# A change to a kernel

A Trainium2 kernel in raw Bass. Each change is traced through the code before it is run; then its result is given, and at the end why.

## The inputs

From the reference program:

~~~python
D_MODEL = 1024
BATCH = 1
SEQ = 1024
DEPTH = 1
DEC_BATCH = 8
DEC_SEQ = 8
PAST_LEN = 8192
PAGE_SIZE = 128
W_LRU = D_MODEL
LRU_BLOCKS = 8
LRU_BW = W_LRU // LRU_BLOCKS
CONV_W = 4
RG_C = 8.0
GLA_HEADS = 4
GLA_DK = (D_MODEL // 2) // GLA_HEADS
GLA_DV = D_MODEL // GLA_HEADS
GATE_RANK = 16
GATE_NORM = 16.0
CHUNK = 64
IN_SIZES = [W_LRU, W_LRU, GLA_HEADS * GLA_DK, GLA_HEADS * GLA_DK,
            GLA_HEADS * GLA_DV, GLA_HEADS * GLA_DV, GATE_RANK, 2 * D_MODEL]
N_IN = sum(IN_SIZES)
IN_SPLITS = [int(s) for s in np.cumsum(IN_SIZES)[:-1]]
EPS = 1e-6
kernel_name = "hawk_gla_parallel_gated_step"
_drawn_inputs = setup_inputs
def setup_inputs(seed: int = 0) -> dict:
    key = jax.random.key(seed)
    ks = jax.random.split(key, 24)
    nrm = lambda k_, shape, s: jax.random.normal(k_, shape, jnp.float32) * s
    u = jax.random.uniform(ks[9], (DEPTH, W_LRU), jnp.float32, 0.9, 0.999)
    s = u ** (1.0 / RG_C)
    lam = jnp.log(s) - jnp.log1p(-s)
    return {
        "x_prompt": nrm(ks[0], (BATCH, SEQ, D_MODEL), 1.0),
        "x_sample": nrm(ks[1], (DEC_BATCH, DEC_SEQ, D_MODEL), 1.0),
        "state_lru_h": nrm(ks[2], (DEPTH, DEC_BATCH, W_LRU), 0.5),
        "state_lru_conv": nrm(ks[3], (DEPTH, DEC_BATCH, CONV_W - 1, W_LRU), 1.0),
        "state_gla": nrm(ks[4], (DEPTH, DEC_BATCH, GLA_HEADS, GLA_DK, GLA_DV), 0.5),
        "norm_g": 1.0 + nrm(ks[5], (DEPTH, D_MODEL), 0.01),
        "w_in": nrm(ks[6], (DEPTH, D_MODEL, N_IN), D_MODEL ** -0.5),
        "conv_w": nrm(ks[7], (DEPTH, CONV_W, W_LRU), CONV_W ** -0.5),
        "conv_b": nrm(ks[8], (DEPTH, W_LRU), 0.01),
        "w_r": nrm(ks[10], (DEPTH, LRU_BLOCKS, LRU_BW, LRU_BW), LRU_BW ** -0.5),
        "b_r": nrm(ks[11], (DEPTH, W_LRU), 0.01),
        "w_i": nrm(ks[12], (DEPTH, LRU_BLOCKS, LRU_BW, LRU_BW), LRU_BW ** -0.5),
        "b_i": nrm(ks[13], (DEPTH, W_LRU), 0.01),
        "lam": lam,
        "w_a2": nrm(ks[14], (DEPTH, GATE_RANK, GLA_HEADS * GLA_DK), GATE_RANK ** -0.5),
        "b_a": nrm(ks[15], (DEPTH, GLA_HEADS * GLA_DK), 0.01),
        "gla_norm_g": 1.0 + nrm(ks[16], (DEPTH, GLA_HEADS * GLA_DV), 0.01),
        "w_lru_o": nrm(ks[17], (DEPTH, W_LRU, D_MODEL), W_LRU ** -0.5),
        "w_gla_o": nrm(ks[18], (DEPTH, GLA_HEADS * GLA_DV, D_MODEL), (GLA_HEADS * GLA_DV) ** -0.5),
        "b_merge": nrm(ks[19], (DEPTH, 2 * D_MODEL), 0.01),
        "w_out": nrm(ks[20], (DEPTH, D_MODEL, D_MODEL), D_MODEL ** -0.5),
        "final_norm_g": 1.0 + nrm(ks[21], (D_MODEL,), 0.01),
    }
def setup_inputs(seed=0):
    import zlib
    import numpy as np
    out = dict(_drawn_inputs(seed))
    spreads = {}
    factors = {'norm_g': 3.746,
     'b_r': 38.698,
     'b_i': 26.418,
     'b_a': 24.294,
     'gla_norm_g': 46.607,
     'b_merge': 28.717,
     'final_norm_g': 30.141,
     'conv_b': 3.263}
    for name, (base, spread) in spreads.items():
        noise = np.random.default_rng([zlib.crc32(name.encode()), seed]).standard_normal(out[name].shape)
        drawn = base * np.exp(spread * noise) if base else spread * noise
        out[name] = __import__('jax').numpy.asarray(drawn.astype(out[name].dtype))
    for name, factor in factors.items():
        out[name] = (out[name] * factor).astype(out[name].dtype)
    return out
~~~

## The kernel

This version passes the check below. Parts that the changes do not touch are left out, as marked.

~~~python
import concourse.bass as bass
from concourse import mybir
from contextlib import ExitStack
F32 = mybir.dt.float32
F32R = mybir.dt.float32r
BF16 = mybir.dt.bfloat16
U32 = mybir.dt.uint32
U16 = mybir.dt.uint16
ALU = mybir.AluOpType
ACT = mybir.ActivationFunctionType
P = 128
D = 1024
KT = D // P
SEQ = 1024
NSEQ, SLEN = 8, 8
STOK = NSEQ * SLEN
NTOK = SEQ + STOK
PIECE = 364
PIECES = 3
TOK = PIECE * PIECES
CONV = 4
HIST = CONV - 1
# ... lines 23 to 28 left out
NCHUNK = SEQ // CHUNK
TTILES = NCHUNK + 1
# ... lines 31 to 36 left out
COL_X, COL_Z, COL_Q, COL_K, COL_V, COL_ZG = 0, D, 2 * D, 2 * D + 512, 3 * D, 4 * D
COL_A = 5 * D
COL_GA = COL_A + RANK
COL_GB = COL_GA + D
N_IN = COL_GB + D
R_CONVW, R_CONVB, R_BR, R_BI, R_LAM, R_GN, R_BM, R_BA = 0, 4, 5, 6, 7, 8, 9, 11
R_H0, R_CS = 12, 20
NROW = R_CS + NSEQ * HIST
# ... lines 45 to 66 left out
def build(nc, t, out):
    ctx = ExitStack()
    with ctx:
        base = -(-nc.sbuf_base // 32) * 32
        def at(name, shape, dt, offset):
            return nc.alloc_sbuf_tensor_at(name, shape, dt, offset=base + offset)
        TILE = TOK * 4
# ... lines 74 to 80 left out
        xn = at("xn", [P, 2, KT, TOK], F32R, o_xn)
        raw = at("raw", [P, 2, KT, P], F32, o_raw)
        whi = at("whi", [P, 2, KT, P], F32R, o_hi)
        wlo = at("wlo", [P, 2, KT, P], F32R, o_lo)
        keep = at("keep", [P, KT, TOK], F32, o_keep)
        a = [o_const]
        def take(name, shape, dt, size):
            h = at(name, shape, dt, a[0])
            a[0] += -(-size // 32) * 32
            return h
        ident = take("ident", [P, P], F32, P * 4)
        vec = take("vec", [P, KT, NROW], F32, KT * NROW * 4)
# ... lines 93 to 95 left out
        rstd = take("rstd", [P, 32], F32, 128)
        o_glaconst = a[0]
        ones = take("ones", [P, P], F32, P * 4)
        notfirst = take("notfirst", [P, TOK], BF16, TOK * 2)
# ... lines 100 to 105 left out
        alo = take("alo", [3 * A2, TOK], F32R, TILE)
        tails = at("tails", [P, KT, NTAIL], F32, o_alo)
        o_last = o_alo + -(-(PIECES - 1) * PIECE * 4 // 32) * 32
        aw = at("aw", [P, KT, A2], F32R, o_last)
        araw = at("araw", [P, KT, RANK], F32, o_alo + KT * NTAIL * 4)
        assert KT * NTAIL * 4 + KT * RANK * 4 <= o_last - o_alo and o_last + KT * A2 * 4 <= o_alo + TILE
        o_work = a[0]
        w = [o_work]
        def work(name, shape, dt, size):
            h = at(name, shape, dt, w[0])
# ... lines 116 to 118 left out
        xc = work("xc", [P, TOK], F32, TILE)
        late = at("late", [P, 2, TOK], F32, w[0])
        xcs = work("xcs", [P, 2, TOK], F32R, 2 * TILE)
        tr = work("tr", [P, TOK], F32, TILE)
        ti = work("ti", [P, TOK], F32, TILE)
        dec = work("dec", [P, TOK], F32, TILE)
        wt = work("wt", [P, TOK], F32, TILE)
        tz = work("tz", [P, TOK], F32, TILE)
        sz = work("sz", [P, TOK], F32, TILE)
        hh = work("hh", [P, TOK], F32, TILE)
        fix = work("fix", [P, NSEQ], F32, NSEQ * 4)
        graw = work("graw", [P, 2, P], F32, 2 * P * 4)
        ghi = work("ghi", [P, 2, P], F32R, 2 * P * 4)
        glo = work("glo", [P, 2, P], F32R, 2 * P * 4)
        xt = at("xt", [P, TTILES, D], F32, o_work)
# ... lines 134 to 139 stand in the diff
        qb = work("qb", [P, TOK], F32, TILE)
        kb = work("kb", [P, TOK], F32, TILE)
        gb = work("gb", [P, TOK], F32, TILE)
        skey = at("skey", [P, P], F32R, w[0])
        svhi = at("svhi", [P, DV], F32R, w[0] + P * 4)
        svlo = at("svlo", [P, DV], F32R, w[0] + (P + DV) * 4)
        dd = work("dd", [P, TOK], F32, TILE)
        qk = work("qk", [P, 2, TOK], F32, 2 * TILE)
        qks = work("qks", [P, len(SLEVELS), STOK], F32, len(SLEVELS) * STOK * 4)
        vT = work("vT", [P, TOK], F32, TILE)
        vv = work("vv", [P, TTILES, DV], F32, TTILES * DV * 4)
        att = work("att", [P, TTILES, P], F32, TTILES * P * 4)
        skeys = at("skeys", [P, NSEQ, P], F32R, w[0])
        kt = work("kt", [P, TOK], F32, TILE)
        kT = work("kT", [P, TTILES, P], F32, TTILES * P * 4)
# ... lines 155 to 157 left out
        assert w[0] <= nc.sbuf_usable_end - base and o_work + 2 * KT * TILE <= nc.sbuf_usable_end - base
        assert NTAIL * KT * 4 <= TILE
        oo = [gb, kb]
        inv = qk[:, 1, :]
        ring = [dd, kt]
        wos = at("wos", [P, 2, KT, D], F32R, o_xn)
        woraw = at("woraw", [P, D], F32, o_xn + 2 * KT * D * 4)
        mal = at("mal", [P, 2, NTOK], F32, o_glaconst)
        assert o_glaconst + 2 * NTOK * 4 <= o_work
        w[0] = o_work
        ms = (whi, wlo)
        xr = work("xr", [P, 2, D], F32, 2 * D * 4)
        yy = work("yy", [P, 2, D], F32, 2 * D * 4)
        fng = work("fng", [P, D], F32, D * 4)
        junk1 = work("junk1", [P, D], F32, D * 4)
        ylo = work("ylo", [STOK, D], F32, D * 4)
# ... lines 174 to 179 stand in the diff
            return ps[:, b + j, 0:columns(j).stop - columns(j).start]
        def slot3(b):
            return ps[:, b:b + PIECES, 0:PIECE]
        def p3(ap):
            return ap.rearrange("p (a b) -> p a b", a=PIECES)
        scratch = nc.dram_tensor("branch_a", (KT, P, TOK), F32, kind="Internal").ap()
# ... lines 186 to 192 stand in the diff
            "r_done", "i_done", "r_tanh", "i_tanh", "a_ok", "t_ok", "i_x", "a_sq", "w_ok", "m_ok", "u_ok",
            "fix_step", "h_ok", "hz_ok", "h_tail", "tails_T", "tails_ok", "tails_out",
            "act_hi", "act_lo", "ga_done", "ma_ok", "ma_out",
            "dve_passed", "pe_passed", "sp_passed", "act_passed",
            "alo_in", "alo_hi", "alo_lo", "alo_mm", "alo_first", "alo_ok", "wa2_in", "wa2_hi", "wa2_lo", "att_zero", "c_full", "c_act", "c_dve",
            "g_abs", "g_exp", "g_ln", "g_ok", "b_ok", "q_ok", "k_ok", "lev_d", "lev_e", "lev_qk", "vT_ok",
            "kt_d", "kt_e", "kt_ok", "qb_e", "qb_ok", "dlast_ok", "st_ok", "ktm_ok", "att_step", "st0_in", "st_out", "st0_out",
            "smp_hi", "smp_lo", "smask_ok", "o_sq", "sq_sum", "n_rstd", "zg_tanh", "zg_silu", "o_norm", "og0_ok", "og1_ok",
            "gb_tanh0", "gb_tanh1", "wo_in", "wo_hi", "wo_lo", "mal_in0", "mal_in1", "yb_part", "merged0", "merged1",
            "fng_in", "m_hi", "m_lo", "y_mm", "y_res", "y_sq", "y_rms", "y_rstd", "y_ok", "y_out0", "y_out1",
            "ylo_ok", "ylo_add", "yh_mm", "yh_res", "yh_sq", "yh_sum", "yh_rms",
        )}
        s_x = [sem(f"x_in{n}") for n in range(4)]
        s_raw = [sem(f"raw_in{n}") for n in range(2)]
        s_xr = [sem(f"xr_in{n}") for n in range(2)]
# ... lines 208 to 229 left out
        w_in = t["w_in"][0].rearrange("(k p) n -> p k n", p=P)
# ... lines 231 to 239 left out
        SAMPLE, LAST = 1, TTILES - 1
        def store_y(sp, n):
            dst, r0, nr = y_rows[ORDER[n]]
            if n == LAST:
                for e in range(2):
                    sp.wait_ge(s["y_ok"], n + 1 + e)
                    sp.dma_start(dst[r0:r0 + nr, e * 512:(e + 1) * 512], yy[0:nr, n % 2, e * 512:(e + 1) * 512]).then_inc(y_out[n % 2], 16)
                return
            sp.wait_ge(s["y_ok"], n + 1)
            sp.dma_start(dst[r0:r0 + nr, :], yy[0:nr, n % 2, :]).then_inc(y_out[n % 2], 16)
        block = ctx.enter_context(nc.Block())
        @block.sync
        def _(sp):
            def load_x(n):
                src, r0, nr = x_rows[n]
# ... lines 255 to 263 stand in the diff
            row(R_CONVW, t["conv_w"][0])
            for r, name in ((R_CONVB, "conv_b"), (R_BR, "b_r"), (R_BI, "b_i"), (R_LAM, "lam"), (R_GN, "gla_norm_g"), (R_BA, "b_a")):
                row(r, t[name])
            row(R_BM, t["b_merge"].rearrange("o (r d) -> (o r) d", r=2))
            row(R_H0, t["state_lru_h"][0])
# ... lines 269 to 275 stand in the diff
            def load(n, slot, src):
                sp.wait_ge(s["lo_ok"], n - 1)
                sp.sem_inc(s["sp_passed"], 1)
                sp.dma_start(raw[:, slot], src).then_inc(s_raw[slot], 16)
            def load_gates(i):
                sp.dma_start(graw[:, 0], t["w_r"][0][i]).then_inc(s["g_in"], 16)
                sp.dma_start(graw[:, 1], t["w_i"][0][i]).then_inc(s["g_in"], 16)
            sp.wait_ge(s["x_T"], TTILES)
            load_gates(0)
            sp.dma_start(araw[:, :, :], w_in[:, :, COL_A:COL_A + RANK]).then_inc(s["alo_in"], 16)
            with sp.Fori(1, KT) as i:
                load(2 * i, 0, w_in[:, :, bass.ds(i * P + COL_X, P)])
                load(2 * i + 1, 1, w_in[:, :, bass.ds(i * P + COL_Z, P)])
                sp.wait_ge(s["g_lo"], i)
                load_gates(i)
            for i in range(2):
                load(N_MIXA + i, i, w_in[:, :, COL_GA + i * P:COL_GA + (i + 1) * P])
            with sp.Fori(0, KT - 2) as i:
                load(2 * i + N_MIXA + 2, 0, w_in[:, :, bass.ds(i * P + (COL_GA + 2 * P), P)])
# ... lines 295 to 297 left out
            with sp.Fori(0, HEADS) as h:
                for j, (col, step) in enumerate(((COL_Q, P), (COL_K, P), (COL_V, DV), (COL_V + P, DV), (COL_ZG, DV), (COL_ZG + P, DV))):
                    load(6 * h + (N_GLA + j), (N_GLA + j) % 2, w_in[:, :, bass.ds(h * step + col, P)])
# ... lines 301 to 305 left out
            with sp.Fori(0, KT // 2) as i:
                for j in range(2):
                    load(2 * i + (N_GB + j), (N_GB + j) % 2, w_in[:, :, bass.ds(i * 2 * P + (COL_GB + j * P), P)])
            sp.wait_ge(s["ma_out"], 16 * KT)
            with sp.Fori(0, KT // 2) as i:
                for j in range(2):
# ... lines 312 to 316 left out
                    sp.dma_start(mal[:, j, :], scratch[2 * i + j][:, 0:NTOK]).then_inc(mal_in[j], 16)
            sp.wait_ge(s["job_done"], N_YB + KT)
            sp.dma_start(fng[:, :], t["final_norm_g"].rearrange("(o d) -> o d", o=1).to_broadcast([P, D])).then_inc(s["fng_in"], 16)
            for n in range(TTILES):
# ... lines 321 to 326 left out
            store_y(sp, TTILES - 1)
# ... lines 328 to 331 left out
        def _(pool):
            n = [0]
            def step(ins):
                n[0] += 1
                ins.then_inc(s["pool_step"], 1)
                pool.wait_ge(s["pool_step"], n[0])
            for name in STARTS_AT_ONE:
                pool.sem_inc(s[name], 1)
            step(pool.memset(ident[:, :], 0.0))
            pool.affine_select(out=ident[:, :], in_=ident[:, :], compare_op=ALU.not_equal, fill=1.0, base=0,
                               pattern=[[-1, P]], channel_multiplier=1).then_inc(s["ident_ok"], 1)
            def lo(i, c):
                pool.wait_ge(s["hi_ok"], 2 * i + (c + 1))
                pool.tensor_tensor(wlo[:, c % 2], raw[:, c % 2], whi[:, c % 2].bitcast(F32), ALU.subtract).then_inc(s["lo_ok"], 1)
# ... lines 346 to 368 left out
            step(pool.memset(notfirst[:, SEQ:NTOK].rearrange("p (n c) -> p n c", c=SLEN)[:, :, 0:1], 0.0))
            pool.memset(notfirst[:, NTOK:TOK], 0.0).then_inc(s["masks_ok"], 1)
            lo(1, 1)
            with pool.Fori(2, (N_YB + KT) // 2) as i:
                lo(i, 0)
                lo(i, 1)
        @block.tensor
        def _(pe):
            def split_product(dst, wh, wl, mh, ml, first, last):
                pe.matmul(dst, wh, mh, start=first, stop=False)
                pe.matmul(dst, wh, ml, start=False, stop=False)
                return pe.matmul(dst, wl, mh, start=False, stop=last)
            def piece(c, b, mov, j, ks=range(KT)):
                for k in ks:
                    cols = columns(j)
# ... lines 384 to 389 stand in the diff
                    ins = piece(c, b, mov, j)
                ins.then_inc(s["job_done"], 1)
            def x_transpose(n):
                nr = x_rows[n][2]
                pair = ps[:, bankX[n % 2], :]
                pe.wait_ge(s["x_scaled"], n + 1)
                if n >= 2:
                    pe.wait_ge(s["x_lo"], n - 1)
                for k in range(KT):
                    ins = pe.transpose(pair[:, k // 4, (k % 4) * P:(k % 4) * P + nr], xt[0:nr, n, k * P:(k + 1) * P],
                                       ident[0:nr, 0:nr])
                ins.then_inc(s["x_T"], 1)
# ... lines 402 to 432 stand in the diff
            pe.wait_ge(s["pad_ok"], 2)
            pe.wait_ge(s["vec_ok"], 1)
            piece(0, bankA, xn, 2).then_inc(s["job_done"], 1)
            piece(1, bankB, xn, 2).then_inc(s["job_done"], 1)
            def gate_pair(i, evacuated, gates):
                pe.wait_ge(s["xc_lo"], i + 1)
                pe.wait_ge(s["g_lo"], i + 1)
                for g in gates:
                    b = (bankA, bankB)[g]
                    if g == 0:
                        pe.wait_ge(s["x_evac"], evacuated)
                        pe.wait_ge(s["r_tanh"], i + ONE)
                    else:
                        pe.wait_ge(s["z_silu"], i + (ONE + 1))
                    for j in range(PIECES):
                        cols = columns(j)
                        ins = split_product(part_of(b, j), ghi[:, g, :], glo[:, g, :], xcs[:, 0, cols], xcs[:, 1, cols],
                                            True, True)
                    ins.then_inc(s["r_done"] if g == 0 else s["i_done"], 1)
            with pe.Fori(0, KT - 1) as i:
                pe.wait_ge(s["x_evac"], i + 1)
                pe.wait_ge(s["r_tanh"], i + ONE)
                job(i, N_LRU + 2, bankA, xn)
                gate_pair(i, i + 2, (1, 0))
                pe.wait_ge(s["i_tanh"], i + (ONE + 1))
                job(i, N_LRU + 3, bankB, xn)
            gate_pair(KT - 1, KT, (0, 1))
            pe.wait_ge(s["r_tanh"], KT + ONE)
            job(0, N_MIXA, bankA, xn)
            pe.wait_ge(s["i_tanh"], KT + ONE)
            job(0, N_MIXA + 1, bankB, xn)
            pe.wait_ge(s["ga_done"], 1)
            job(0, N_MIXA + 2, bankA, xn)
            pe.wait_ge(s["ga_done"], 2)
            with pe.Fori(0, KT - 3) as i:
                pe.wait_ge(s["ma_ok"], i + ONE)
                pe.wait_ge(s["lo_ok"], 2 * i + (N_MIXA + 4))
                for k in range(KT):
                    pe.wait_ge(s["act_lo"], k + 1)
                    piece(N_MIXA + 3, bankB, act_s, 0, range(k, k + 1))
                piece(N_MIXA + 3, bankB, act_s, 1)
                piece(N_MIXA + 3, bankB, act_s, 2).then_inc(s["job_done"], 1)
                pe.wait_ge(s["ga_done"], i + 3)
                job(i, N_MIXA + 4, bankA, xn)
# ... lines 477 to 483 left out
            for k in range(KT):
                ins = pe.transpose(ps[0:NTAIL, 6 + k // 4, (k % 4) * P:(k % 4 + 1) * P], tails[:, k, :], ident[:, :])
# ... lines 486 to 488 left out
            for j in range(PIECES):
                for k in range(KT):
                    for r in range(2):
                        ins = pe.matmul(ps[0:2 * RANK, bankA + j, 0:PIECE], aw[:, k, :], xn[:, r, k, j * PIECE:(j + 1) * PIECE],
                                        start=(k == 0 and r == 0), stop=(k == KT - 1 and r == 1))
                ins.then_inc(s["alo_mm"], 1)
            pe.wait_ge(s["masks_ok"], 1)
            pe.wait_ge(s["alo_ok"], 2)
            pe.wait_ge(s["lo_ok"], N_GLA + 1)
            piece(N_GLA, bankA, xn, 0)
            piece(N_GLA, bankA, xn, 1)
            pe.wait_ge(s["alo_ok"], PIECES)
            piece(N_GLA, bankA, xn, 2).then_inc(s["job_done"], 1)
            pe.wait_ge(s["tails_ok"], 2)
            pe.wait_ge(s["ma_ok"], KT + ONE)
            with pe.Fori(0, HEADS) as h:
# ... lines 505 to 507 left out
                def gate(j):
                    def emit(b):
                        return pe.matmul(ps[:, b, 0:PIECE], wa2[:, :], alo[:, j * PIECE:(j + 1) * PIECE], start=True, stop=True)
                    c_step(f"g{j}", emit)
                def diagonal(n):
                    def emit(b):
                        for c in range(4):
                            cols = slice((4 * n + c) * P, (4 * n + c + 1) * P)
                            ins = pe.matmul(ps[:, b, c * P:(c + 1) * P], kb[:, cols], qb[:, cols], start=True, stop=True)
# ... lines 517 to 526 left out
                def turn(n):
                    def emit(b):
                        for i in range(2):
                            ins = pe.transpose(ps[:, b, i * P:(i + 1) * P], att[:, 4 * n + 2 * i + 1, :], ident[:, :])
                        return ins
                    c_step(f"att{n}", emit)
                def sample_levels(b):
                    for l, m in enumerate(SLEVELS):
                        pe.matmul(ps[0:STOK, b, 32 * l:32 * l + 32], qks[:, l, :], half(qks[:, l, :], m, 1), start=True, stop=True)
                    return pe.matmul(ps[0:STOK, b, 128:128 + STOK], kb[:, SEQ:NTOK], qb[:, SEQ:NTOK], start=True, stop=True)
                def transposes(prefix, src, groups):
                    for name in groups:
                        g = "abc".index(name)
                        def emit(b):
                            if g == 2:
                                pe.sem_inc(s["pe_passed"], 1)
                            for n in range(4 * g, min(4 * g + 4, TTILES)):
                                nr = P if n < NCHUNK else STOK
                                ins = pe.transpose(ps[0:nr, b, (n % 4) * P:(n % 4 + 1) * P], src[:, n * P:n * P + nr], ident[:, :])
# ... lines 546 to 563 left out
                def part(c, b, j, ks=range(KT)):
                    ins = piece(N_GLA + c, b, xn, j, ks)
# ... lines 566 to 589 left out
                def mean_square(j):
                    def emit(b):
                        return pe.matmul(ps[:, b, 0:PIECE], ones[:, :], qk[:, 0, j * PIECE:(j + 1) * PIECE], start=True, stop=True)
                    c_step(f"nrm{j}", emit)
                def start_job(c):
                    pe.wait_ge(s["lo_ok"], 6 * h + (N_GLA + c + 1))
# ... lines 596 to 682 left out
            job(0, N_GB + 1, bankB, xn)
            with pe.Fori(1, KT // 2) as i:
                for j, b in ((0, bankA), (1, bankB)):
                    pe.wait_ge(gb_tanh[j], i + ONE)
                    job(i, N_GB + j, b, xn)
# ... lines 688 to 695 left out
            def out_part(slot, e, ks):
                b = (bankA, bankB)[slot]
                for k in ks:
                    ins = split_product(ps[:, b + e, :], ms[0][:, slot, k, :], ms[1][:, slot, k, :],
# ... lines 700 to 719 left out
            out_part(0, 1, (KT - 1,)).then_inc(s["y_mm"], 1)
            pe.wait_ge(merged[1], KT // 2 + ONE)
            sample_tile()
            with pe.Fori(1, NCHUNK // 2) as i:
                for slot in range(2):
                    pe.wait_ge(s["y_res"], 2 * i + (slot - 1))
                    out_tile(2 * i + slot, slot)
            pe.wait_ge(s["y_res"], NCHUNK - 1)
            pe.wait_ge(s["m_lo"], LAST + 2)
            for e in range(2):
                out_part(0, e, range(KT)).then_inc(s["yh_mm"], 1)
        @block.scalar
        def _(act):
            def hi(i, c):
                act.wait_ge(s_raw[c % 2], 16 * i + 16 * (c // 2 + 1))
# ... lines 735 to 741 stand in the diff
                nr = x_rows[n][2]
                act.wait_ge(s_x[n % 4], 16 * (n // 4 + 1))
                act.activation(junk0[0:nr, :], xt[0:nr, n, :], ACT.Square, accum_out=ssum[0:nr, n:n + 1]).then_inc(s["x_sq"], 1)
                act.wait_ge(s["x_sq"], n + 1)
                act.wait_ge(s["eps_ok"], 1)
                act.activation(rstd[0:nr, n:n + 1], ssum[0:nr, n:n + 1], ACT.Sqrt, scale=1.0 / D, bias=ssum[0:nr, 31:32]).then_inc(s["x_rms"], 1)
            def x_hi(n):
                nr = x_rows[n][2]
                act.wait_ge(s["x_T"], n + 1)
                act.activation(xn[:, 0, :, n * P:n * P + nr].rearrange("p (a c) n -> p a c n", a=2),
                               ps[:, bankX[n % 2], :].rearrange("p a (c n) -> p a c n", n=P)[:, :, :, 0:nr],
# ... lines 753 to 765 stand in the diff
            act.wait_ge(s["tiny_ok"], 1)
            act.activation(tiny[:, 0, :], tiny[:, 0, :], ACT.Exp, scale=-1.0).then_inc(s["tiny_ok"], 1)
            act.wait_ge(s["x_T"], TTILES)
            act.wait_ge(s["x_lo"], TTILES)
            def evacuate_x(i):
                act.wait_ge(s["x_tail"], i + ONE)
                act.activation(xbuf[:, HIST:HIST + 2 * PIECE].rearrange("p (a b) -> p a b", a=2), ps[:, bankA:bankA + 2, 0:PIECE], ACT.Copy)
                act.activation(xbuf[:, HIST + 2 * PIECE:XS], ps[:, bankA + 2, 0:SEQ - 2 * PIECE], ACT.Copy)
                act.activation(xbuf[:, XS:XW].rearrange("p (q n) -> p q n", q=NSEQ)[:, :, HIST:HIST + SLEN],
                               ps[:, bankA + 2, SEQ - 2 * PIECE:NTOK - 2 * PIECE].rearrange("p (q n) -> p q n", q=NSEQ),
                               ACT.Copy).then_inc(s["x_evac"], 1)
            def gate_hi(i):
                act.wait_ge(s["g_in"], 32 * (i + 1))
                act.activation(ghi[:, :, :], graw[:, :, :], ACT.Copy).then_inc(s["g_hi"], 1)
            def conv_hi(i):
                act.wait_ge(s["conv_step"], 8 * (i + 1))
                act.activation(xcs[:, 0, :], xc[:, :], ACT.Copy).then_inc(s["xc_hi"], 1)
# ... lines 783 to 786 left out
            def i_gate_tanh(i, dst):
                act.wait_ge(s["dvec_ok"], 1)
# ... lines 789 to 804 left out
            hi(0, 2)
# ... lines 806 to 808 left out
            hi(0, 3)
            conv_hi(0)
            def act_step(i):
# ... lines 812 to 815 left out
                hi(i, 4)
# ... lines 817 to 819 left out
            with act.Fori(0, KT - 2) as i:
# ... lines 821 to 823 left out
                hi(i, 5)
# ... lines 825 to 828 left out
            hi(KT - 2, 5)
# ... lines 830 to 833 left out
            act.activation(aw[:, :, 0:RANK], araw[:, :, :], ACT.Copy).then_inc(s["alo_hi"], 1)
            hi(0, N_MIXA + 2)
# ... lines 836 to 844 left out
            for k in range(3):
                act.activation(act_s[:, 0, k, :], keep[:, k, :], ACT.Copy).then_inc(s["act_hi"], 1)
            act.wait_ge(s["act_lo"], 1)
            gate_a(0, bankA, N_MIXA + 1)
            with act.Fori(3, KT) as i:
                act.activation(act_s[:, 0, i, :], keep[:, i, :], ACT.Copy).then_inc(s["act_hi"], 1)
            act.wait_ge(s["act_lo"], 3)
            gate_a(1, bankB, N_MIXA + 2)
            hi(0, N_MIXA + 3)
            gate_a(2, bankA, N_MIXA + 3)
            hi(0, N_MIXA + 4)
            act.wait_ge(s["act_lo"], KT)
            with act.Fori(0, KT - 3) as i:
                hi(i, N_MIXA + 5)
                store_a(i)
                gate_a(i + 3, bankA, 2 * i + (N_MIXA + 5))
                hi(i, N_MIXA + 6)
            hi(0, N_MIXA + 2 * KT - 1)
            store_a(KT - 3)
            hi(0, N_MIXA + 2 * KT)
            store_a(KT - 2)
            hi(0, N_MIXA + 2 * KT + 1)
            store_a(KT - 1)
            act.wait_ge(s["tails_T"], 1)
            for j in range(PIECES):
                act.wait_ge(s["alo_mm"], j + 1)
                for r in (0, 2):
                    ins = act.activation(alo[r * A2:(r + 1) * A2, j * PIECE:(j + 1) * PIECE], ps[0:A2, bankA + j, 0:PIECE], ACT.Copy)
                ins.then_inc(s["alo_first"], 1)
            act.wait_ge(s["ma_out"], 16 * KT)
            for n in range(2):
                act.activation(trow[:, n * 512:(n + 1) * 512], ps[0:NTAIL, 6 + n, :], ACT.Copy).then_inc(s["tails_ok"], 1)
# ... lines 877 to 880 left out
            def wa2_high(h):
                act.wait_ge(s["wa2_in"], 96 * h + 96)
                act.activation(wa2[:, :], wa2_raw[:, :], ACT.Copy).then_inc(s["wa2_hi"], 1)
            def act_head(h, last):
# ... lines 885 to 888 left out
                def token_tiles(prefix, dst, groups):
                    for name in groups:
                        g = "abc".index(name)
                        full(prefix + name)
                        if g < 2:
                            act.activation(dst(4 * g, 4, P), ps[:, bank(prefix + name), :].rearrange("p (c n) -> p c n", n=P),
                                           ACT.Copy).then_inc(s["c_act"], 1)
                        else:
                            act.activation(dst(8, 1, STOK), ps[0:STOK, bank(prefix + name), 0:P].rearrange("p (c n) -> p c n", n=P),
                                           ACT.Copy).then_inc(s["c_act"], 1)
                def level_exp(l):
                    m = LEVELS[l]
                    n = SEQ if m > SLEVELS[0] else NTOK
# ... lines 902 to 907 left out
                act.activation(p3(qb[:, :]), slot3(bankA), ACT.Copy, scale=float(DK) ** -0.5).then_inc(s["q_ok"], 1)
                hi(3 * h, N_GLA + 2)
                act.wait_ge(s["og0_ok"], h + ONE)
                for j in range(PIECES):
                    full(f"g{j}")
                    act.sem_inc(s["act_passed"], 1)
                    act.activation(gb[:, j * PIECE:(j + 1) * PIECE], ps[:, bank(f"g{j}"), 0:PIECE], ACT.Identity,
# ... lines 915 to 923 left out
                act.activation(p3(kb[:, :]), slot3(bankB), ACT.Copy).then_inc(s["k_ok"], 1)
                level_exp(0)
                level_exp(1)
                hi(3 * h, N_GLA + 3)
# ... lines 928 to 931 left out
                act.activation(p3(vT[:, :]), slot3(bankA), ACT.Copy).then_inc(s["vT_ok"], 1)
                hi(3 * h, N_GLA + 4)
# ... lines 934 to 943 left out
                act.activation(p3(vT[:, :]), slot3(bankB), ACT.Copy).then_inc(s["vT_ok"], 1)
                hi(3 * h, N_GLA + 5)
                token_tiles("vt1", value1, "a")
                act.activation(dlast[:, 0:NCHUNK], gb[:, CHUNK - 1:SEQ:CHUNK], ACT.Exp, scale=1.0 / GATE_NORM)
                act.activation(dlast[:, NCHUNK:NCHUNK + NSEQ], gb[:, SEQ + SLEN - 1:NTOK:SLEN], ACT.Exp, scale=1.0 / GATE_NORM).then_inc(s["dlast_ok"], 1)
                act.wait_ge(s["kt_d"], h + 1)
                act.activation(kt[:, 0:NTOK], kt[:, 0:NTOK], ACT.Exp, scale=1.0 / GATE_NORM).then_inc(s["kt_e"], 1)
# ... lines 951 to 955 left out
                hi(3 * h, N_GLA + 6)
                token_tiles("kT", key, "abc")
                for n in range(2):
                    full(f"att{n}")
                    act.activation(att[:, 4 * n + 1:4 * n + 4:2, :], ps[:, bank(f"att{n}"), 0:2 * P].rearrange("p (c n) -> p c n", n=P),
                                   ACT.Copy).then_inc(s["c_act"], 1)
                act.wait_ge(s["qb_ok"], h + 1)
                act.wait_ge(*emptied(h, "kTc"))
                act.activation(skey[0:STOK, :], kT[0:STOK, NCHUNK, :], ACT.Copy)
                for r in range(2):
                    ins = act.activation(svhi[r * STOK:(r + 1) * STOK, :], vv[0:STOK, NCHUNK, :], ACT.Copy)
# ... lines 967 to 970 left out
                for g in range(2):
                    for d in range(VH):
                        full(f"O{g}{d}")
                        act.activation(oo[d][:, g * 512:(g + 1) * 512], ps[:, bank(f"O{g}{d}"), :], ACT.Copy).then_inc(s["c_act"], 1)
                def squares(cols):
                    for d in range(VH):
                        act.activation(qk[:, d, cols], oo[d][:, cols], ACT.Square).then_inc(s["o_sq"], 1)
                act.wait_ge(*emptied(h, "O11"))
                squares(slice(0, SEQ))
                hi(3 * h, N_GLA + 7)
                full("Os")
                act.activation(oo[0][:, SEQ:NTOK], ps[:, bank("Os"), 0:STOK], ACT.Copy)
                act.activation(oo[1][:, SEQ:NTOK], ps[:, bank("Os"), STOK:2 * STOK], ACT.Copy).then_inc(s["c_act"], 1)
                act.wait_ge(*emptied(h, "Os"))
                squares(slice(SEQ, TOK))
# ... lines 986 to 988 left out
                for j in range(PIECES):
                    full(f"nrm{j}")
                    act.activation(inv[:, j * PIECE:(j + 1) * PIECE], ps[:, bank(f"nrm{j}"), 0:PIECE], ACT.Ln,
# ... lines 992 to 1004 left out
            def gated_hi(i):
                act.activation(act_s[:, 0, i, :], keep[:, i, :], ACT.Copy).then_inc(s["act_hi"], 1)
            def gate_b(i, j):
# ... lines 1008 to 1011 left out
                hi(i, N_GB + j + 2)
# ... lines 1013 to 1021 left out
            def w_out_hi(i, j):
                act.wait_ge(s["wo_in"], 32 * i + 16 * (j + 1))
                act.activation(wos[:, 0, 2 * i + j, :], woraw[:, :], ACT.Copy).then_inc(s["wo_hi"], 1)
            with act.Fori(0, KT // 2 - 1) as i:
                for j in range(2):
                    w_out_hi(i, j)
                    act.wait_ge(s["job_done"], 2 * i + (N_YB + j + 1))
                    hi(i, N_YB + j + 2)
            for j in range(2):
                w_out_hi(KT // 2 - 1, j)
            def merged_hi(n):
# ... lines 1033 to 1035 left out
                ins = act.activation(ms[0][:, n % 2, :, 0:nr], keep[:, :, r0:r0 + nr], ACT.Copy)
                if n == SAMPLE:
                    ins = act.activation(ms[1][:, n % 2, :, 0:nr], keep[:, :, r0:r0 + nr], ACT.Copy)
# ... lines 1039 to 1042 left out
            act.activation(ms[0][:, 0, 0:KT - 1, :], keep[:, 0:KT - 1, 0:P], ACT.Copy).then_inc(s["m_hi"], 1)
            act.wait_ge(s["job_done"], N_YB + KT)
            act.wait_ge(merged[1], KT // 2 + ONE)
            act.activation(ms[0][:, 0, KT - 1, :], keep[:, KT - 1, 0:P], ACT.Copy).then_inc(s["m_hi"], 1)
            for n in range(LAST):
                nr = x_rows[ORDER[n]][2]
                merged_hi(n + 1)
                if n == SAMPLE:
                    act.wait_ge(s["y_mm"], n + 1)
                    act.activation(ylo[:, :].rearrange("p (a b) -> p a b", a=2), ps[STOK:P, bankB:bankB + 2, :], ACT.Copy,
                                   scale=0.25).then_inc(s["ylo_ok"], 1)
                act.wait_ge(s["y_res"], n + 1)
                act.activation(junk1[0:nr, :], yy[0:nr, n % 2, :], ACT.Square, accum_out=ssum[0:nr, 16 + n:17 + n]).then_inc(s["y_sq"], 1)
                act.wait_ge(s["y_sq"], n + 1)
                act.activation(rstd[0:nr, 16 + n:17 + n], ssum[0:nr, 16 + n:17 + n], ACT.Sqrt, scale=1.0 / D,
                               bias=ssum[0:nr, 31:32]).then_inc(s["y_rms"], 1)
            for e in range(2):
                act.wait_ge(s["yh_res"], e + 1)
                act.activation(junk1[:, e * 512:(e + 1) * 512], yy[:, LAST % 2, e * 512:(e + 1) * 512], ACT.Square,
                               accum_out=ssum[:, 16 + LAST + e:17 + LAST + e]).then_inc(s["yh_sq"], 1)
            act.wait_ge(s["yh_sq"], 2)
            act.wait_ge(s["yh_sum"], 1)
            act.activation(rstd[:, 16 + LAST:17 + LAST], ssum[:, 17 + LAST:18 + LAST], ACT.Sqrt, scale=1.0 / D,
                           bias=ssum[:, 16 + LAST:17 + LAST]).then_inc(s["yh_rms"], 1)
# ... lines 1067 to 1076 stand in the diff
                dve.wait_ge(s["x_hi"], n + 1)
                for a in range(2):
                    ks = slice(a * KT // 2, (a + 1) * KT // 2)
                    ins = dve.tensor_tensor(xn[:, 1, ks, cols], ps[:, bankX[n % 2], :].rearrange("p a (c n) -> p a c n", n=P)[:, a, :, 0:nr],
                                            xn[:, 0, ks, cols].bitcast(F32), ALU.subtract)
                ins.then_inc(s["x_lo"], 1)
            def x_scale(n):
                nr = x_rows[n][2]
                dve.wait_ge(s["x_rms"], n + 1)
# ... lines 1086 to 1092 stand in the diff
                x_lo(n)
                if n + 2 < TTILES:
                    x_scale(n + 2)
                if n == 4:
                    dve.wait_ge(s["rows_T"], 1)
                    dve.tensor_copy(vec[:, :, :], ps[:, bankR, 0:KT * NROW].rearrange("p (k r) -> p k r", k=KT)).then_inc(s["vec_ok"], 1)
            n_tiny = [2]
            def tiny_step(ins):
                n_tiny[0] += 1
                ins.then_inc(s["tiny_ok"], 1)
                dve.wait_ge(s["tiny_ok"], n_tiny[0])
            dve.wait_ge(s["tiny_ok"], 2)
            e, r, q, mx, v = (tiny[:, n, :] for n in range(5))
            tiny_step(dve.tensor_scalar(r, e, 2.0, None, ALU.add))
            tiny_step(dve.reciprocal(r, r))
            tiny_step(dve.tensor_tensor(e, e, r, ALU.mult))
# ... lines 1109 to 1118 left out
            dve.tensor_scalar(dvec[:, :, V_BMA:V_BMB + 1], vec[:, :, R_BM:R_BM + 2], 0.5, None, ALU.mult).then_inc(s["dvec_ok"], 1)
            dve.wait_ge(s["x_T"], TTILES)
            dve.memset(xbuf[:, 0:HIST], 0.0)
            dve.memset(xc[:, NTOK:TOK], 0.0)
            hist = xbuf[:, XS:XW].rearrange("p (q n) -> p q n", q=NSEQ)
            def conv(i):
                dve.tensor_copy(hist[:, :, 0:HIST], vec[:, i, R_CS:NROW].rearrange("p (q n) -> p q n", q=NSEQ)).then_inc(s["hist_ok"], 1)
# ... lines 1126 to 1129 left out
                xcq = xc[:, SEQ:NTOK].rearrange("p (q n) -> p q n", q=NSEQ)
# ... lines 1131 to 1161 left out
            def recurrence(i, gate, ti, dec):
                first_a = dec[:, SEQ:NTOK:SLEN]
                first_u = ti[:, SEQ:NTOK:SLEN]
# ... lines 1165 to 1178 left out
                dve.tensor_copy(tails[:, i, T_H + 1:T_H + 1 + NSEQ], hh[:, SEQ + SLEN - 1:NTOK:SLEN]).then_inc(s["h_tail"], 1)
# ... lines 1180 to 1215 left out
            for j in range(PIECES):
                cols = slice(j * PIECE, (j + 1) * PIECE)
                dve.wait_ge(s["alo_first"], j + 1)
                dve.tensor_tensor(alo[A2:2 * A2, cols], ps[0:A2, bankA + j, 0:PIECE], alo[0:A2, cols].bitcast(F32),
# ... lines 1220 to 1222 left out
            dve.wait_ge(s["masks_ok"], 1)
# ... lines 1224 to 1231 left out
            def dve_head(h, last):
                def full(name):
                    dve.wait_ge(s["c_full"], full_at(h, name))
                def distance(l):
                    m = LEVELS[l]
                    n = SEQ if m > SLEVELS[0] else NTOK
# ... lines 1238 to 1240 left out
                    dve.tensor_tensor(ring[l % 2][:, 0:n].rearrange("p (n m) -> p n m", m=2 * m), v,
                                      v[:, :, m - 1:m].to_broadcast([P, n // (2 * m), 2 * m]), ALU.subtract).then_inc(s["lev_d"], 1)
                def level_operands(l):
# ... lines 1244 to 1248 left out
                    if m in SLEVELS:
                        dst = qks[:, SLEVELS.index(m), :]
                        dve.tensor_tensor(half(dst, m, 0), half(kb[:, SEQ:NTOK], m, 0), half(src[:, SEQ:NTOK], m, 0), ALU.mult)
                        dve.tensor_tensor(half(dst, m, 1), half(qb[:, SEQ:NTOK], m, 1), half(src[:, SEQ:NTOK], m, 1), ALU.mult)
# ... lines 1253 to 1262 left out
                def keep_level(l):
# ... lines 1264 to 1266 left out
                    for w in range(2):
                        dst = att[:, w:NCHUNK:2, :].rearrange("p i (q h m) -> p i q h m", h=2, m=m)[:, :, :, 1 - w, :]
                        mask = lmask[:, l, w, :].bitcast(U16).rearrange("p (o q m) -> p o q m", o=1, m=m).to_broadcast([P, PAIRS, 64 // m, m])
# ... lines 1270 to 1272 left out
                def keep_diagonal(n):
                    full(f"dg{n}")
                    order(f"dg{n}")
                    mask = ident[:, :].bitcast(U32).rearrange("p (o m) -> p o m", o=1).to_broadcast([P, 4, P])
# ... lines 1277 to 1294 left out
                for l in range(1, len(LEVELS)):
# ... lines 1296 to 1298 left out
                    if l == len(LEVELS) - 2:
                        dve.wait_ge(s["lev_qk"], h * len(LEVELS) + (l + 1))
                        for c0, c1, n in ((0, SEQ, CHUNK), (SEQ, NTOK, SLEN)):
                            v = gb[:, c0:c1].rearrange("p (c n) -> p c n", n=n)
                            ins = dve.tensor_tensor(kt[:, c0:c1].rearrange("p (c n) -> p c n", n=n),
                                                    v[:, :, n - 1:n].to_broadcast([P, (c1 - c0) // n, n]), v, ALU.subtract)
# ... lines 1305 to 1308 left out
                dve.tensor_tensor(kt[:, 0:NTOK], kt[:, 0:NTOK], kb[:, 0:NTOK], ALU.mult).then_inc(s["kt_ok"], 1)
# ... lines 1310 to 1317 left out
                dve.copy_predicated(att[0:STOK, NCHUNK, 0:STOK], ident[0:STOK, 0:STOK].bitcast(U32),
# ... lines 1319 to 1343 left out
                dve.tensor_tensor(skeys[:, :, :], skey[:, :].bitcast(F32).rearrange("p (o n) -> p o n", o=1).to_broadcast([P, NSEQ, P]),
                                  smask[:, :].rearrange("p (q o) -> p q o", o=1).to_broadcast([P, NSEQ, P]), ALU.mult).then_inc(s["ktm_ok"], 1)
                def add_squares(m):
                    cols = (slice(0, SEQ), slice(SEQ, TOK))[m]
                    dve.wait_ge(s["o_sq"], 4 * h + (2 * m + 2))
                    dve.tensor_tensor(qk[:, 0, cols], qk[:, 0, cols], qk[:, 1, cols], ALU.add).then_inc(s["sq_sum"], 1)
# ... lines 1350 to 1383 left out
            def merge(i, j):
# ... lines 1385 to 1392 left out
                dve.tensor_tensor(tile[:, 0:NTOK], tile[:, 0:NTOK], mal[:, j, :], ALU.add).then_inc(merged[j], 1)
            def first_lo(m):
                ks = (slice(0, KT - 1), slice(KT - 1, KT))[m]
# ... lines 1396 to 1414 left out
            for n in range(LAST):
# ... lines 1416 to 1434 left out
                r = rstd[0:nr, 16 + n:17 + n]
# ... lines 1436 to 1438 left out
            halves = [slice(e * 512, (e + 1) * 512) for e in range(2)]
# ... lines 1440 to 1442 left out
            for e in range(2):
                dve.wait_ge(s["yh_mm"], e + 1)
                dve.scalar_tensor_tensor(y[:, halves[e]], ps[:, bankA + e, :], 0.25, xr[:, LAST % 2, halves[e]], ALU.mult, ALU.add).then_inc(s["yh_res"], 1)
                if e == 0:
                    dve.wait_ge(s["yh_sq"], 1)
                    dve.tensor_scalar(ssum[:, 16 + LAST:17 + LAST], ssum[:, 16 + LAST:17 + LAST], 1.0 / D, EPS, ALU.mult, ALU.add).then_inc(s["yh_sum"], 1)
            dve.wait_ge(s["yh_rms"], 1)
            r = rstd[:, 16 + LAST:17 + LAST]
            dve.reciprocal(r, r).then_inc(s["y_rstd"], 1)
            dve.wait_ge(s["y_rstd"], TTILES)
            for e in range(2):
                dve.scalar_tensor_tensor(y[:, halves[e]], y[:, halves[e]], r, fng[:, halves[e]], ALU.mult, ALU.mult).then_inc(s["y_ok"], 1)
INPUTS = ["x_prompt", "x_sample", "state_lru_h", "state_lru_conv", "state_gla", "norm_g", "w_in", "conv_w", "conv_b",
          "w_r", "b_r", "w_i", "b_i", "lam", "w_a2", "b_a", "gla_norm_g", "w_lru_o", "w_gla_o", "b_merge", "w_out",
          "final_norm_g"]
OUTPUTS = [(1, SEQ, D), (NSEQ, SLEN, D), (1, 1, D), (1, 1, HIST, D), (1, 1, HEADS, DK, DV),
           (1, NSEQ, D), (1, NSEQ, HIST, D), (1, NSEQ, HEADS, DK, DV)]
# ... lines 1460 to 1473 left out
~~~

## The check

Each version is built for the chip and then run in the instruction-level simulator with its race detector on. The run must end, and the outputs must be finite and agree with the reference within bounds. A version can fail by a data race, a semaphore race, a deadlock, NaN or inf, wrong values, a read of memory that it has not written, or a refusal by the build. The simulator fills memory that was never written with NaN and refuses most reads of bytes that still belong to an earlier tile.

## Change 1, to the kernel above

~~~diff
--- before.py
+++ after.py
@@ -134,6 +134,8 @@
         ngb = at("ngb", [P, D], F32, o_work + TTILES * D * 4)
         junk0 = at("junk0", [P, D], F32, o_work + (TTILES + 1) * D * 4)
         rows = at("rows", [NROW, D], F32, o_work + (TTILES + 2) * D * 4)
+        ngr = at("ngr", [1, D], F32, o_work + (TTILES + 3) * D * 4)
+        one = at("one", [1, P], F32, o_work + (TTILES + 4) * D * 4)
         act_s = at("act_s", [P, 2, KT, TOK], F32R, o_work)
         trow = at("trow", [NTAIL, D], F32, o_keep)
         w[0] = o_work
@@ -174,6 +176,7 @@
         ps = ctx.enter_context(nc.psum_tensor("ps", [P, 8, 512], F32))
         bankA, bankB = 0, 3
         bankX, bankR = (slice(6, 8), slice(4, 6)), 2
+        NG_BANKS = slice(1, 4, 2)
         def columns(j):
             return slice(j * PIECE, min((j + 1) * PIECE, NTOK))
         def part_of(b, j):
@@ -186,7 +189,7 @@
         def sem(name):
             return ctx.enter_context(nc.semaphore(name))
         s = {n: sem(n) for n in (
-            "rows_in", "ng_in", "ident_ok", "rows_T", "vec_ok", "dvec_ok", "tiny_ok", "masks_ok", "pool_step",
+            "rows_in", "ng_in", "one_ok", "ng_mm", "ng_ok", "ident_ok", "rows_T", "vec_ok", "dvec_ok", "tiny_ok", "masks_ok", "pool_step",
             "x_sq", "x_rms", "x_rstd", "x_scaled", "x_T", "x_hi", "x_lo", "pad_ok", "eps_ok",
             "hi_ok", "lo_ok", "job_done",
             "g_in", "g_hi", "g_lo", "x_evac", "hist_ok", "conv_step", "x_tail", "xc_hi", "xc_lo", "z_tanh", "z_silu",
@@ -255,9 +258,10 @@
                 sp.dma_start(xt[0:nr, n, :], src[r0:r0 + nr, :]).then_inc(s_x[n % 4], 16)
             load_x(0)
             load_x(1)
+            sp.dma_start(raw[:, 0], w_in[:, :, COL_X:COL_X + P]).then_inc(s_raw[0], 16)
             load_x(2)
-            sp.dma_start(raw[:, 0], w_in[:, :, COL_X:COL_X + P]).then_inc(s_raw[0], 16)
             load_x(3)
+            sp.dma_start(raw[:, 1], w_in[:, :, COL_Z:COL_Z + P]).then_inc(s_raw[1], 16)
             def row(r, ap):
                 sp.dma_start(rows[r:r + ap.shape[0], 0:ap.shape[1]], ap).then_inc(s["rows_in"], 16)
             sp.wait_ge(s["pad_ok"], 1)
@@ -269,7 +273,6 @@
             row(R_CS, t["state_lru_conv"][0].rearrange("b k w -> (b k) w"))
             sp.wait_ge(s["x_sq"], 1)
             load_x(4)
-            sp.dma_start(raw[:, 1], w_in[:, :, COL_Z:COL_Z + P]).then_inc(s_raw[1], 16)
             for n in range(5, TTILES):
                 sp.wait_ge(s["x_sq"], n - 3)
                 load_x(n)
@@ -384,6 +387,11 @@
                     ins = split_product(part_of(b, j), whi[:, c % 2, k, :], wlo[:, c % 2, k, :],
                                         mov[:, 0, k, cols], mov[:, 1, k, cols], k == 0, k == KT - 1)
                 return ins
+            def token_columns(n):
+                cols = slice(n * P, min((n + 1) * P, PIECE))
+                for k in range(KT):
+                    split_product(ps[:, bankA, cols], whi[:, 0, k, :], wlo[:, 0, k, :], xn[:, 0, k, cols], xn[:, 1, k, cols],
+                                  k == 0, k == KT - 1)
             def job(i, c, b, mov):
                 pe.wait_ge(s["lo_ok"], 2 * i + (c + 1))
                 for j in range(PIECES):
@@ -402,31 +410,42 @@
             def keep_busy(count):
                 for _ in range(count):
                     pe.transpose(ps[:, bankA, 0:P], ident[:, :], ident[:, :])
+            pe.wait_ge(s["one_ok"], 1)
+            pe.wait_ge(s["ng_in"], 16)
+            for e in range(2):
+                ins = pe.matmul(ps[:, NG_BANKS, :][:, e, :], one[:, :], ngr[:, e * 512:(e + 1) * 512], start=True, stop=True)
+            ins.then_inc(s["ng_mm"], 1)
             pe.wait_ge(s["ident_ok"], 1)
-            keep_busy(36)
-            for n in range(4):
-                x_transpose(n)
-                keep_busy(8 if n < 3 else 2)
-            pe.wait_ge(s["rows_in"], 16 * 10)
-            for k in range(KT):
-                ins = pe.transpose(ps[:, bankR, k * NROW:(k + 1) * NROW], rows[:, k * P:(k + 1) * P], ident[0:NROW, 0:NROW])
-            ins.then_inc(s["rows_T"], 1)
+            keep_busy(14)
+            x_transpose(0)
+            keep_busy(6)
+            x_transpose(1)
+            keep_busy(8)
+            pe.wait_ge(s["lo_ok"], 1)
+            for n in range(3):
+                pe.wait_ge(s["x_lo"], n + 1)
+                token_columns(n)
+                if n < 2:
+                    x_transpose(n + 2)
+                if n == 1:
+                    pe.wait_ge(s["rows_in"], 16 * 10)
+                    for k in range(KT):
+                        ins = pe.transpose(ps[:, bankR, k * NROW:(k + 1) * NROW], rows[:, k * P:(k + 1) * P], ident[0:NROW, 0:NROW])
+                    ins.then_inc(s["rows_T"], 1)
             FIRST, SECOND = range(KT // 2), range(KT // 2, KT)
-            pe.wait_ge(s["x_lo"], 3)
-            pe.wait_ge(s["lo_ok"], 1)
-            piece(0, bankA, xn, 0, FIRST)
             x_transpose(4)
-            piece(0, bankA, xn, 0, SECOND)
-            x_transpose(5)
+            pe.wait_ge(s["ng_ok"], 1)
+            pe.wait_ge(s["x_scaled"], 2)
             pe.wait_ge(s["lo_ok"], 2)
             piece(1, bankB, xn, 0, FIRST)
+            x_transpose(5)
+            piece(1, bankB, xn, 0, SECOND)
             x_transpose(6)
-            piece(1, bankB, xn, 0, SECOND)
-            x_transpose(7)
             pe.wait_ge(s["x_lo"], 6)
             piece(0, bankA, xn, 1, FIRST)
+            x_transpose(7)
+            piece(0, bankA, xn, 1, SECOND)
             x_transpose(8)
-            piece(0, bankA, xn, 1, SECOND)
             pe.wait_ge(s["x_lo"], TTILES - 1)
             piece(1, bankB, xn, 1)
             pe.wait_ge(s["x_lo"], TTILES)
@@ -735,7 +754,7 @@
                 if not isinstance(i, int) or c >= 2:
                     act.wait_ge(s["job_done"], 2 * i + (c - 1))
                 act.activation(whi[:, c % 2], raw[:, c % 2], ACT.Copy).then_inc(s["hi_ok"], 1)
-            act.dma_start(ngb[:, :], t["norm_g"][0:1, :].to_broadcast([P, D])).then_inc(s["ng_in"], 16)
+            act.dma_start(ngr[:, :], t["norm_g"][0:1, :]).then_inc(s["ng_in"], 16)
             act.wait_ge(s["eps_ok"], 1)
             act.activation(rstd[:, 31:32], ssum[:, 31:32], ACT.Sqrt)
             def x_rms(n):
@@ -753,13 +772,14 @@
                                ACT.Copy).then_inc(s["x_hi"], 1)
             x_rms(0)
             x_rms(1)
+            act.wait_ge(s["ng_mm"], 1)
+            act.activation(ngb[:, :].rearrange("p (a b) -> p a b", a=2), ps[:, NG_BANKS, :], ACT.Copy).then_inc(s["ng_ok"], 1)
+            hi(0, 0)
             for n in range(TTILES):
                 x_hi(n)
                 if n + 2 < TTILES:
                     x_rms(n + 2)
                 if n == 1:
-                    hi(0, 0)
-                if n == 3:
                     hi(0, 1)
             act.wait_ge(s["vec_ok"], 1)
             act.activation(tiny[:, 0, :], vec[:, :, R_LAM], ACT.Abs).then_inc(s["tiny_ok"], 1)
@@ -1067,10 +1087,11 @@
         @block.vector
         def _(dve):
             dve.memset(ssum[:, 31:32], EPS).then_inc(s["eps_ok"], 1)
+            dve.memset(one[:, :], 1.0).then_inc(s["one_ok"], 1)
             dve.memset(rows[:, :], 0.0).then_inc(s["pad_ok"], 1)
             dve.memset(xn[:, :, :, NTOK:TOK].bitcast(F32), 0.0)
             dve.memset(ps[:, bankA + 2:bankB + 3:3, NTOK - 2 * PIECE:PIECE], 0.0).then_inc(s["pad_ok"], 1)
-            dve.wait_ge(s["ng_in"], 16)
+            dve.wait_ge(s["ng_mm"], 1)
             def x_lo(n):
                 nr = x_rows[n][2]
                 cols = slice(n * P, n * P + nr)
@@ -1086,7 +1107,12 @@
                 dve.reciprocal(rstd[0:nr, n:n + 1], rstd[0:nr, n:n + 1]).then_inc(s["x_rstd"], 1)
                 dve.wait_ge(s["x_rstd"], n + 1)
                 tile = xt[0:nr, n, :]
-                dve.scalar_tensor_tensor(tile, tile, rstd[0:nr, n:n + 1], ngb[0:nr, :], ALU.mult, ALU.mult).then_inc(s["x_scaled"], 1)
+                if n == 2:
+                    dve.wait_ge(s["ng_ok"], 1)
+                gains = ngb[0:nr, :]
+                if n < 2:
+                    tile, gains = tile.rearrange("p (a b) -> p a b", a=2), ps[0:nr, NG_BANKS, :]
+                dve.scalar_tensor_tensor(tile, tile, rstd[0:nr, n:n + 1], gains, ALU.mult, ALU.mult).then_inc(s["x_scaled"], 1)
             x_scale(0)
             x_scale(1)
             for n in range(TTILES):
~~~

### Trace

1. The diff, hunk by hunk.
- Allocation: new `ngr` [1, D] and `one` [1, P] at `o_work + (TTILES+3)*D*4` and `+ (TTILES+4)*D*4`.
- `NG_BANKS = slice(1, 4, 2)`: PSUM banks 1 and 3.
- New semaphores `one_ok`, `ng_mm`, `ng_ok`.
- Sync queue: both `raw` loads move earlier; `raw[:, 1]` no longer follows `x_sq >= 1`.
- PE: `token_columns(n)` writes bank 0 in column groups, in place of `piece(0, bankA, xn, 0)`.
- PE prologue: a broadcast matmul into banks 1 and 3, reordered transposes and pieces, new waits `ng_ok >= 1` and `x_scaled >= 2`.
- ScalarE: the `norm_g` DMA now fills `ngr`.
- ScalarE: a Copy from banks 1, 3 into `ngb`; `hi(0, 0)` and `hi(0, 1)` move earlier.
- VectorE: memset of `one`; the wait on `ng_in` becomes a wait on `ng_mm`.
- VectorE: `x_scale(0)` and `x_scale(1)` read gains from PSUM; `x_scale(2)` waits on `ng_ok`.

2. Do the new tensors overlap live data? `x_rows` covers 1024 prompt tokens in tiles of `P` plus the sample tile, and `s_x`/`x_transpose(8)` give `TTILES` = 9. `rows` lies at 45056..49152, `ngr` at 49152..53248, `one` at 53248..53760 from `o_work`. All are under `2 * KT * TILE` = 69888, which the assert covers. The LRU tiles alias `rows` and `ngr`: with TILE = 4368, `graw` begins after ten tiles plus `xbuf`, whose size is left out. Its load waits on `x_T >= TTILES`, which comes from a transpose issued long after the broadcast matmul. The Trainium skill, "PSUM — Partial Sum Buffer", states that matmuls complete in program order, so both reads of `one` and `ngr` are finished by then.

3. First writers of the new names. `one`: `dve.memset(one, 1.0)` raises `one_ok`, PE waits for 1. `ngr`: ScalarE's DMA raises `ng_in` by 16, PE waits for 16. The matmul has K = 1, M = 128, N = 512 in fp32: one bank each, `start=True`. Banks 1 and 3 are written whole before `ng_mm` becomes 1. `ngb` is written by the ScalarE Copy, and its first reader `x_scale(2)` waits on `ng_ok`. The `scalar_tensor_tensor` has one PSUM tensor input, shapes [128, 2, 512] on both sides. All legal.

4. The pad memset: `bankA + 2:bankB + 3:3` is `2:6:3`, banks 2 and 5. Neither is 1 or 3, and `keep_busy` writes bank 0. No overlap with the broadcast.

5. Who reads banks 1 and 3, and what orders the readers? Two engines do.
- ScalarE: `x_rms(0)`, `x_rms(1)`, `act.wait_ge(s["ng_mm"], 1)`, then `act.activation(ngb..., ps[:, NG_BANKS, :], ACT.Copy)`.
- VectorE: `dve.wait_ge(s["ng_mm"], 1)`, then `x_scale(0)` and `x_scale(1)`, each with `gains = ps[0:nr, NG_BANKS, :]`, nr = 128.

The waits ahead of `x_scale(0)`'s read are `ng_mm >= 1`, `x_rms >= 1`, `x_rstd >= 1`. Ahead of `x_scale(1)`'s: `x_rms >= 2`, `x_rstd >= 2`. The line `dve.wait_ge(s["ng_ok"], 1)` stands under `if n == 2`, so it guards neither. On ScalarE nothing between `x_rms(1)` and the Copy waits on `x_scaled`; the first such dependence is `x_hi(0)` through `x_T >= 1`, after the Copy.

6. Running that by hand. ScalarE's Sqrt of tile 1 raises `x_rms` to 2. Its next datapath instruction is the Copy, which reads 1024 fp32 columns per partition from banks 1 and 3, all 128 partitions. The same increment releases VectorE's reciprocal for tile 1, a one-column op, and directly after it the `scalar_tensor_tensor` that streams the same two banks on the same partitions. One event starts both reads, and `x_scale(0)`'s read is equally unordered with the Copy. The Trainium skill, "PSUM — Partial Sum Buffer", states that two different engines on one bank and quadrant at once collide, a ScalarE read against a VectorE read included, with an error raised and mostly wrong data for the readers. No semaphore separates these reads on any schedule: a PSUM bank conflict between ScalarE and VectorE in banks 1 and 3.

7. Overwrites of banks 1 and 3. Bank 3 is next written by `piece(1, bankB, xn, 0, FIRST)`, preceded by `ng_ok >= 1` and `x_scaled >= 2`: both readers done. Bank 1 is written by `piece(0, bankA, xn, 1, FIRST)`, later still on PE. Closed by those two waits.

8. `token_columns` in bank 0. n = 0: columns 0..128, n = 1: 128..256, n = 2: 256..364. Each group has 24 matmuls with `start` on the first only. Does a later `start` spoil an earlier group? It clears bits and not data, and each earlier group is complete; the interleaved transposes go to banks 6:8, 4:6 and 2. All `keep_busy` calls (14, 6, 8) come before `token_columns(0)`, none after. Inputs: `x_lo >= n+1` covers both halves of `xn` for tile n, since `x_lo` waits on `x_hi`; `lo_ok >= 1` covers `whi[:, 0]`, `wlo[:, 0]`. Columns 0..364 are all produced, as `piece(0, bankA, xn, 0)` did.

9. Inputs of the reordered pieces. `piece(1, bankB, xn, 0)` needs tokens 0..364, covered by `x_lo >= 3` from the last loop trip, and `lo_ok >= 2`. Piece 1 spans 364..728, tiles 2 to 5, behind `x_lo >= 6`. `x_transpose(n)` keeps `x_lo >= n-1` before reusing its bank pair. Tiles 0 to 8 are each transposed once, in order, so `x_T` still reaches 9.

10. A cycle of waits? `lo_ok >= 1` needs `hi(0, 0)`, now ahead of `x_hi(0)`, waiting only on `s_raw[0] >= 16`. PE trip 0 needs `x_lo >= 1`: `x_T` 1, `x_hi(0)`, `x_lo(0)`, all available. `x_transpose(2)` needs `x_scaled >= 3`: `x_rms(2)` follows `x_hi(0)`, `ng_ok` is already raised. `x_transpose(4)` needs `x_scale(4)` after `x_lo(2)`, and `x_rms(4)` after `x_hi(2)`; `hi(0, 1)` sits before these and needs only `s_raw[1] >= 16`. `rows_in >= 160` needs `pad_ok >= 1` alone. Where Pool issues `lo(0, 0)` and `lo(0, 1)` is left out. The printed waits form no cycle.

11. `pad_ok >= 1` on the sync queue: the `rows` memset still increments first in the code, with the same two producers as before; the added memset uses `one_ok`. `s_raw[0]` and `s_raw[1]` each have one DMA in flight until `load` passes its `lo_ok` wait. The row transposes into bank 2 come two transposes earlier than before, still behind `rows_in`, which itself follows only the first `pad_ok` increment; `x_scaled >= 1` follows the bank-2 memset on VectorE and precedes them on PE.

12. Weighing. Space, operands, first writers, accumulation groups and wait chains close. The one open finding is step 6: the ScalarE Copy into `ngb` and VectorE's `x_scale(0)`/`x_scale(1)` read banks 1 and 3 with no order between them, early in the prologue, before any other fault could appear. The doubt is whether a read against a read is reported when the simulated timing is kind; since `x_rms` reaching 2 launches both, overlap is likely too. The forecast is a PSUM bank conflict, reported as a data race.

Verdict before the run: it fails with a data race (chance of passing: 30 in 100).

### Result

The version failed with a data race.

~~~text
PsumBankConflict: PSUM bank conflict (core 0): DVE READ(ps) and the earlier Activation READ(ps) both use PSUM bank 1, partitions 0-31, and nothing orders them: the earlier instruction is Activation instruction #7 and engine DVE is only synchronized with Activation instructions through #4.
Prior Instruction I-3350 : ACT Activation wait:S[ng_mm]>=1 out=[dt.float32@ngb_86_set:[[1024, 128], [1, 1024]]] in=[dt.float32@ps_set+512:[[4096, 128], [1024, 2], [1, 512]], 0, 1, 0] func=ActivationFunctionType.Copy  update:S[ng_ok]++1
Current Instruction I-4337 : DVE TensorScalarPtr wait:S[x_rstd]>=1 out=[dt.float32@xt_85_set:[[9216, 128], [1, 1024]]] in=[dt.float32@xt_85_set:[[9216, 128], [1, 1024]], dt.float32@rstd_59_set:[[32, 128], [1, 1]], dt.float32@ps_set+512:[[4096, 128], [1024, 2], [1, 512]]] op0=AluOpType.mult reverse0=False op1=AluOpType.mult reverse1=False apply_transpose=False is_tensor_scalar_addr=False is_scalar_tensor_tensor=True is_tensor_tensor_scan=False negate_second_output=False  update:S[x_scaled]++1
~~~

## Trying a fix

Step 6 found it: the Copy updating `ng_ok` (Activation #7) and the tile 0 scaling after `x_rstd>=1` both read bank 1, with DVE ordered only through #4. One reader must follow the other; a ScalarE wait for `x_scaled` 2 also orders `x_scale(1)` and bank 3.

~~~diff
--- before.py
+++ after.py
@@ -774,4 +774,5 @@
             x_rms(1)
             act.wait_ge(s["ng_mm"], 1)
+            act.wait_ge(s["x_scaled"], 2)
             act.activation(ngb[:, :].rearrange("p (a b) -> p a b", a=2), ps[:, NG_BANKS, :], ACT.Copy).then_inc(s["ng_ok"], 1)
             hi(0, 0)
~~~

Both VectorE reads of banks 1 and 3 then finish before the Copy starts. The wait closes no cycle: both scalings need only `ng_mm` and `x_rms` up to 2, raised ahead of it, and `x_scale(2)` alone needs `ng_ok`. The PE's bank 3 writes stay behind both readers. What remains is a second fault hidden by the early stop, in `token_columns`, the reordered pieces or a left-out line; a pass is likely. Chance of passing: 87 in 100.

The patched version passed the check.

The pass confirms that the added wait clears the reported conflict and that no further fault shows, though the patched version was not run on a chip. It cures: the Copy follows both VectorE reads. The overlap is given up, and `hi(0, 0)` and `x_hi(0)` queue behind the wait. "`x_scale(2)` alone needs `ng_ok`" is false: `pe.wait_ge(s["ng_ok"], 1)` needs it too. By the printed code an `ng_ok` wait before `x_scale(0)` would also serve; it was not run.

## Why change 1 failed

The rule is in the Trainium skill, "PSUM — Partial Sum Buffer": two engines must not access one bank and quadrant at once, even read against read.

Before the change the gains reached `ngb` in SBUF by DMA behind `ng_in`, so neither engine read them from PSUM.

By the same page a chip is harmed when the reads overlap: status 1004 and mostly wrong read data, and near the edge of the overlap wrong data even without the error. Not run on a chip.

The trace in hindsight. Steps 5 and 6 decided it. Step 6 led with `x_scale(1)`; the message names the scaling of tile 0, which it also called unordered. Its "One event starts both reads", repeated in step 12, is too strong: the Copy also waits for `ng_mm`, and `x_scale(1)`'s read also queues behind `x_scale(0)`. The missing order does not rest on it.

Step 11 is false in "come two transposes earlier than before": the row transposes follow `x_transpose(3)`, the fourth, in both versions. Step 2's "ten tiles plus `xbuf`" omits the 32 bytes of `fix`.

Step 12's doubt is settled: read against read is reported on missing order ("nothing orders them"). The 9216 stride of `xt` confirms `TTILES` = 9. Step 2 rested on left-out sizes and step 10 on Pool's left-out order; the patched version's pass showed no fault in either. The trace named no second fault, and none appeared.

To carry over. When a change leaves a result in PSUM for both ScalarE and VectorE to read, check for a wait between the two readers of each bank and quadrant. A shared wait on the producing matmul does not order them.
